# A change to a kernel

A Trainium2 kernel in Tile. Each change is traced through the code before it is run; then its result is given, and at the end why.

## The inputs

From the reference program:

~~~python
D_MODEL = 1024
BATCH = 1
SEQ = 1024
DEPTH = 2
N_A = DEPTH // 2
N_B = DEPTH - N_A
EXPAND = 2
A_WIDTH = EXPAND * D_MODEL
POOL_WINDOWS = (2, 4, 8, 16)
N_POOL_GROUPS = len(POOL_WINDOWS)
GROUP_WIDTH = A_WIDTH // N_POOL_GROUPS
HEAD_DIM = 64
N_HEADS = D_MODEL // HEAD_DIM
N_KV_HEADS = max(1, N_HEADS // 8)
GQA_GROUPS = N_HEADS // N_KV_HEADS
B_WIDTH = N_HEADS * HEAD_DIM
WINDOW = 128
BLOCK = 128
N_BUCKETS = 32
MAX_DISTANCE = 128
EPS = 1e-6
NEG_INF = -1e30
kernel_name = "yoco_pool_swa_sink_hybrid"
_drawn_inputs = setup_inputs
def setup_inputs(seed: int = 0) -> dict:
    key = jax.random.key(seed)
    ks = jax.random.split(key, 18)
    D, E, GW = D_MODEL, A_WIDTH, GROUP_WIDTH
    nrm = jax.random.normal
    f32 = jnp.float32
    return {
        "x": nrm(ks[0], (BATCH, SEQ, D), f32),
        "c": nrm(ks[1], (BATCH, D), f32),
        "norm_g": 1.0 + 0.05 * nrm(ks[2], (DEPTH, D), f32),
        "ada_w": 0.5 * D ** -0.5 * nrm(ks[3], (DEPTH, D, 3 * D), f32),
        "ada_b": 0.02 * nrm(ks[4], (DEPTH, 3 * D), f32),
        "a_w_in": D ** -0.5 * nrm(ks[5], (N_A, D, 2 * E), f32),
        "a_w_group": GW ** -0.5 * nrm(ks[6], (N_A, N_POOL_GROUPS, GW, GW), f32),
        "a_scale": 1.0 + 0.1 * nrm(ks[7], (N_A, E), f32),
        "a_w_out": E ** -0.5 * nrm(ks[8], (N_A, E, D), f32),
        "kv_norm_g": 1.0 + 0.05 * nrm(ks[9], (D,), f32),
        "kv_ada_w": 0.5 * D ** -0.5 * nrm(ks[10], (D, 2 * D), f32),
        "kv_ada_b": 0.02 * nrm(ks[11], (2 * D,), f32),
        "w_kv": D ** -0.5 * nrm(ks[12], (D, 2 * N_KV_HEADS * HEAD_DIM), f32),
        "b_w_in": D ** -0.5 * nrm(ks[13], (N_B, D, 2 * B_WIDTH), f32),
        "b_sinks": 0.5 * nrm(ks[14], (N_B, N_HEADS), f32),
        "b_w_out": B_WIDTH ** -0.5 * nrm(ks[15], (N_B, B_WIDTH, D), f32),
        "rel_bias": 0.5 * nrm(ks[16], (N_BUCKETS, N_HEADS), f32),
        "final_g": 1.0 + 0.05 * nrm(ks[17], (D,), f32),
    }
def setup_inputs(seed=0):
    import zlib
    import numpy as np
    out = dict(_drawn_inputs(seed))
    spreads = {}
    factors = {'norm_g': 3.9,
     'ada_b': 3.756,
     'a_scale': 2.896,
     'kv_norm_g': 8.0,
     'kv_ada_b': 8.0,
     'b_sinks': 64.0,
     'rel_bias': 3.267}
    for name, (base, spread) in spreads.items():
        noise = np.random.default_rng([zlib.crc32(name.encode()), seed]).standard_normal(out[name].shape)
        drawn = base * np.exp(spread * noise) if base else spread * noise
        out[name] = __import__('jax').numpy.asarray(drawn.astype(out[name].dtype))
    for name, factor in factors.items():
        out[name] = (out[name] * factor).astype(out[name].dtype)
    return out
~~~

## The kernel

This version passes the check below. Parts that the changes do not touch are left out, as marked.

~~~python
from contextlib import ExitStack
import numpy as np
import concourse.bacc as _bacc
import concourse.bass as bass
import concourse.tile as _tile
from concourse import mybir
from concourse.bass_utils import run_bass_kernel_spmd as _run
from concourse.masks import make_identity
from concourse._compat import with_exitstack
F32 = mybir.dt.float32
F32R = mybir.dt.float32r
AF = mybir.ActivationFunctionType
ALU = mybir.AluOpType
PSUM = bass.MemoryType.PSUM
P = 128
D = 1024
T = 1024
H = 512
KT = D // P
WINDOWS = (2, 4, 8, 16)
EPS = 1e-6
NEG = -1e30
PAD = 16
C_ADAB, C_NG, C_KVB, C_KVG, C_ASC, C_FG, C_SINK = 0, 48, 64, 80, 88, 104, 112
NPACK = 128
LAGS = (6.0, 6.0)
GAPS = (6.9, 6.9, 6.6, 6.6, 6.6, 6.6, 6.6, 6.6)
FIRST = 3.2
PREP = (2.6, 4.0, 2.5)
FINISH = (1.0, 0.5)
AFTER = (0.1, 0.8, 1.4)
STEP = (1.0, 1.75, 2.1)
LATE = 5
ADA = (0, 0, 0, 2, 4, 4, 4, 4, 4, 4, 1, 1, 1, 1, 0, 0)
STAGED = (0, 0, 0, 0, 0, 0, 1, 1, 2, 2, 1, 1, 1, 1, 1, 0)
ENDS = (0, 1, 3, 5, 7)
CONST_FILL = 44
SLOT_FILL = 32
@with_exitstack
def trunk(ctx, tc, xT, c, pack, ada_first, ada_rest, wu0_in, wg0_in, wa, wg, wao, wkv,
          wb, wbo, bias_in, outT):
    nc = tc.nc
    mm = nc.tensor.matmul
    cp = ctx.enter_context(tc.tile_pool(name="const", bufs=1))
    xp = ctx.enter_context(tc.tile_pool(name="xres", bufs=1))
    wp = ctx.enter_context(tc.tile_pool(name="wts", bufs=2))
    hp = ctx.enter_context(tc.tile_pool(name="hpool", bufs=8))
    sp = ctx.enter_context(tc.tile_pool(name="small", bufs=2))
    pp = ctx.enter_context(tc.tile_pool(name="psum", bufs=1, space=PSUM))
    kp = ctx.enter_context(tc.tile_pool(name="kept", bufs=1, space=bass.MemoryType.DRAM))
    BANKS = {"d": 4, "S": 2, "tp": 1, "o": 1}
    def bank(tag):
        return pp.tile([P, H], F32, tag=tag, name="ps_" + tag, bufs=BANKS[tag])
    pair_at = [1]
    def bank_pair():
        i = pair_at[0]
        pair_at[0] += 1
        return bank("d"), bank(("S", "tp", "S", "o")[i % 4])
    def half(q):
        return slice(q * H, (q + 1) * H)
    pk = cp.tile([P, NPACK], F32, name="pk")
    xt, xk = [], []
    def new_x():
        xt[:] = [xp.tile([P, 2, T], F32, tag="x", name="x", bufs=4) for _ in range(KT // 2)]
        xk[:] = [xt[k // 2][:, k % 2, :] for k in range(KT)]
    new_x()
    ident = cp.tile([P, P], F32, name="ident")
    make_identity(nc, ident)
    ones = cp.tile([P, 1], F32, name="ones")
    nc.vector.memset(ones, 1.0)
    invd = cp.tile([P, 1], F32, name="invd")
    nc.vector.memset(invd, 1.0 / D)
    mhalf = cp.tile([P, 8], F32, name="mhalf")
    nc.vector.memset(mhalf, -0.5)
    rcnt = cp.tile([P, 16], F32, name="rcnt")
    for i in range(16):
        nc.gpsimd.memset(rcnt[:, i:i + 1], float(np.float32(1.0) / np.float32(i + 1)))
    asch = cp.tile([P, 16], F32, name="asch")
    nsink = cp.tile([P, 16], F32, name="nsink")
    early = cp.tile([P, 1], F32, name="early")
    nc.scalar.activation(early, ones, AF.Exp)
    adac = cp.tile([P, 64], F32, name="adac")
    acol = cp.tile([P, 28], F32, name="acol")
    cp.tile([P, CONST_FILL], F32, name="fill")
    def split_w(raw):
        wh = wp.tile([P, 1024], F32R, tag="wh", name="wh")
        nc.scalar.copy(out=wh, in_=raw)
        wl = wp.tile([P, 1024], F32R, tag="wl", name="wl")
        nc.vector.tensor_sub(out=wl, in0=raw, in1=wh.bitcast(F32))
        return wh, wl
    def fetch(*srcs):
        r = []
        for src in srcs:
            r.append(wp.tile([P, 1024], F32, tag="raw", name="raw"))
            nc.sync.dma_start(r[-1], src)
        return r
    def load_w(src):
        return split_w(*fetch(src))
    kept_w, turns = {}, [0]
    def keep(key, hi, lo, queue=nc.sync):
        kept_w[key] = [kp.tile([P, 1024], F32, name="kw") for _ in range(2)]
        for dst, src in zip(kept_w[key], (hi, lo)):
            queue.dma_start(dst, src.bitcast(F32))
    def pair_tiles():
        tags = (("raw", "raw"), ("wh", "wl"), ("wh", "wl"))[turns[0] % 3]
        turns[0] += 1
        return [wp.tile([P, 1024], F32R, tag=t, name="w2") for t in tags]
    def rstd_stats(sq, n, more=None):
        st = bank("o")
        for i, t in enumerate((sq,) if more is None else (sq, more)):
            for j in range(n):
                mm(st[:, j:j + 1], t[:, j * P:(j + 1) * P], invd, start=i == 0 and j == 0,
                   stop=j == n - 1 and (i == 1 or more is None))
        v = sp.tile([P, 8], F32, tag="v", name="v")
        nc.vector.tensor_scalar_add(out=v[:, :n], in0=st[:, :n], scalar1=EPS)
        rs = sp.tile([P, 8], F32, tag="rs", name="rs")
        nc.gpsimd.tensor_tensor(out=rs[:, :n], in0=v[:, :n], in1=mhalf[:, :n], op=ALU.pow)
        return rs
    def rstd_spread(rs, n):
        bc = bank("tp")
        for j in range(n):
            mm(bc[:, j * P:(j + 1) * P], rs[:, j:j + 1].broadcast_to([P, P]), ident,
               start=True, stop=True)
        return bc
    sqh = [None, None]
    sq_t = {}
    def square_s(n, q):
        xs = xk[n][:, half(q)]
        if n == 0:
            sqh[q] = sp.tile([P, H], F32, tag="xn", name="sqh", bufs=5)
            nc.scalar.activation(sqh[q], xs, AF.Square)
        else:
            sq_t[n, q] = sp.tile([P, H], F32, tag="xn", name="sq", bufs=5)
            nc.scalar.activation(sq_t[n, q], xs, AF.Square)
    def square_a(n, q, add=None):
        if n:
            (add or nc.vector).tensor_add(out=sqh[q], in0=sqh[q], in1=sq_t.pop((n, q)))
    def square_add(n, q, add=None):
        square_s(n, q)
        square_a(n, q, add)
    def dense_mm(ps, w, off, acts, k, n):
        lh, ll = w[0][:, off + k * P:off + (k + 1) * P], w[1][:, off + k * P:off + (k + 1) * P]
        mm(ps, lh, acts(k, 0), start=k == 0, stop=False)
        mm(ps, lh, acts(k, 1), start=False, stop=False)
        mm(ps, ll, acts(k, 0), start=False, stop=k == n - 1)
    def passes(ps, w, off, acts, n, start=True, stop=True):
        for k in range(n):
            lh = w[0][:, off + k * P:off + (k + 1) * P]
            ll = w[1][:, off + k * P:off + (k + 1) * P]
            for s, (lhs, hl) in enumerate(((lh, 0), (lh, 1), (ll, 0))):
                for q, p in ps:
                    mm(p, lhs, acts(k, hl, q), start=start and k == 0 and s == 0,
                       stop=stop and k == n - 1 and s == 2)
    with ExitStack() as sa:
        ap = sa.enter_context(tc.tile_pool(name="apool", bufs=1))
        def tmp():
            return ap.tile([P, 2 * PAD + T], F32, tag="tmp", name="tmp", bufs=3)[:, :PAD + T]
        def unit(name, dtype=F32R, shape=(P, 2, 2, H)):
            return ap.tile(list(shape), dtype, tag="h", name=name, bufs=6)
        slots_at = []
        def slot(name):
            if not slots_at:
                slots_at.append(ap.tile([P, SLOT_FILL], F32, name="fill2"))
            return ap.tile([P, 2, H], F32R, tag="wo", name=name, bufs=4)
        dp = sa.enter_context(tc.tile_pool(name="dram", bufs=1, space=bass.MemoryType.DRAM))
        first_t = unit("first", F32, (P, 2, T))
        cact = ap.tile([P, T], F32, name="cact")
        nc.scalar.dma_start(cact[0:1, :], c)
        def ada_dot(raw, ca, col, bcol):
            nc.vector.tensor_tensor_reduce(
                out=raw, in0=raw, in1=ca, scale=0.5, scalar=pk[:, bcol:bcol + 1],
                op0=ALU.mult, op1=ALU.add, accum_out=adac[:, col:col + 1])
        rest_cols = ([(16 + i, C_ADAB + 16 + i) for i in range(8)]
                     + [(48 + i, C_KVB + i) for i in range(16)]
                     + [(24 + i, C_ADAB + 24 + i) for i in range(24)])
        rest_at = [0]
        def ada_step():
            if rest_at[0] < len(rest_cols):
                i = rest_at[0]
                raw = tmp()[:, :T]
                nc.sync.dma_start(raw, ada_rest[i])
                ada_dot(raw, cact, *rest_cols[i])
                rest_at[0] += 1
        def mod_scale(dst, sc, g, n=8):
            nc.vector.scalar_tensor_tensor(
                out=acol[:, dst:dst + n], in0=adac[:, sc:sc + n], scalar=1.0,
                in1=pk[:, g:g + n], op0=ALU.add, op1=ALU.mult)
        wgr = unit("wgr", F32, (P, 4, H))
        wgs = [hp.tile([P, 4, H], F32R, tag="h", name="wgs") for _ in range(2)]
        wus, w0 = [], [unit("w0") for _ in range(4)]
        second_t = ap.tile([P, 2, T], F32, tag="szu", name="second", bufs=1)
# ... lines 192 to 196 left out
        def fetch_c(ci, parts=(slice(0, T),)):
            nc.sync.dma_start(wgr[:, ci, :], wg0_in[ci])
            raws[ci] = wp.tile([P, 1024], F32, tag="raw", name="raw")
            for cols in parts:
                nc.sync.dma_start(raws[ci][:, cols], wu0_in[ci, :, cols])
        def fetch_x(q, ks):
            for k in ks:
                nc.sync.dma_start(xk[k][:, half(q)], xT[k * P:(k + 1) * P, half(q)])
        def fetch_ada(k):
            ads[k] = [wp.tile([P, T], F32, tag=t, name="ad") for t in ("wh", "wl")]
            for i in range(2):
                last = nc.sync.dma_start(ads[k][i], ada_first[k, :, i, :]).ins
            return last
        def split_wg(ci):
            nc.scalar.copy(out=wgs[0][:, ci, :], in_=wgr[:, ci, :])
            nc.gpsimd.tensor_sub(out=wgs[1][:, ci, :], in0=wgr[:, ci, :],
                                 in1=wgs[0][:, ci, :].bitcast(F32))
        def split_wu(ci, cols=slice(0, T)):
            if len(wus) <= ci:
                wus.append(hp.tile([P, 2, T], F32R, tag="h", name="wu"))
            w = wus[ci]
            nc.scalar.copy(out=w[:, 0, cols], in_=raws[ci][:, cols])
            nc.vector.tensor_sub(out=w[:, 1, cols], in0=raws[ci][:, cols],
                                 in1=w[:, 0, cols].bitcast(F32))
        def join_mm(m, ps, ci, passes=(0, 1, 2)):
            for s in passes:
                a, b = ((0, 0), (0, 1), (1, 0))[s]
                mm(ps, wus[ci][:, a, m * P:(m + 1) * P], wgs[b][:, ci, :],
                   start=ci == 0 and s == 0, stop=ci == 3 and s == 2)
        def joined_h(*ms):
            for m in ms:
                nc.scalar.copy(out=w0[m // 2][:, m % 2, 0, :], in_=jb[m])
        def joined_l(*ms):
            for m in ms:
                w = w0[m // 2][:, m % 2]
                nc.vector.tensor_sub(out=w[:, 1, :], in0=jb[m], in1=w[:, 0, :].bitcast(F32))
        def dots(k, i, gain=True):
            ada_dot(ads[k][i], cact, 8 * i + k, C_ADAB + 8 * i + k)
            if i and gain:
                gain_col(k)
        def gain_col(k):
            g = pk[:, C_NG + k:C_NG + k + 1]
            nc.scalar.activation(acol[:, k:k + 1], adac[:, 8 + k:9 + k], AF.Identity,
                                 bias=g, scale=g)
        blk, blk_k = {}, {}
        def block(k, q):
            c, i = k // 4, k % 4
            if (q, c) == (1, 0):
                if (k, q) not in blk_k:
                    t = slot("a21")
                    blk_k[k, q] = t[:, 0, :], t[:, 1, :]
            elif (k, q) not in blk_k:
                if (q, c, i // 2) not in blk:
                    blk[q, c, i // 2] = hp.tile([P, 2, 2, H], F32R, tag="h", name="ha")
                t = blk[q, c, i // 2]
                blk_k[k, q] = t[:, i % 2, 0, :], t[:, i % 2, 1, :]
            return blk_k[k, q]
        def first_parts(k, q):
            return (acol[:, k:k + 1], adac[:, k:k + 1], *block(k, q))
        def first_f(k, q):
            return xk[k][:, half(q)]
        def first_h(k, q):
            a, b, h, _ = first_parts(k, q)
            nc.vector.scalar_tensor_tensor(out=first_f(k, q), in0=first_f(k, q), scalar=a,
                                           in1=rbs[q], op0=ALU.mult, op1=ALU.mult)
            nc.scalar.activation(h, first_f(k, q), AF.Identity, bias=b, scale=1.0)
        def first_l(k, q):
            _, b, h, l = first_parts(k, q)
            nc.vector.scalar_tensor_tensor(out=l, in0=first_f(k, q), scalar=b,
                                           in1=h.bitcast(F32), op0=ALU.add, op1=ALU.subtract)
        psu = {}
        def first_mm(k, q, passes=(0, 1, 2)):
            if k == 0 and 0 in passes:
                for i in range(4):
                    psu[i, q] = bank(("d", ("tp", "o", "S", "S")[i])[q])
            order = [(s, i) for s in passes for i in range(4)]
            if (k, q) == (KT - 1, 1):
                order.sort(key=lambda e: e[1])
            for s, i in order:
                w, hl = ((0, 0), (1, 0), (0, 1))[s]
                mm(psu[i, q], w0[k // 2][:, k % 2, w, i * P:(i + 1) * P], block(k, q)[hl],
                   start=k == 0 and s == 0, stop=k == KT - 1 and s == 2)
        sq2 = [[t[:, 1, half(i)] for i in range(2)] for t in (first_t, second_t)]
        sqs = {}
        def squares(q, *ks):
            for n in ks:
                if n < 2:
                    sqs[n, q] = sq2[q][n]
                elif n % 2 == 0:
                    t = tmp()
                    sqs[n, q], sqs[n + 1, q] = t[:, half(0)], t[:, half(1)]
                nc.scalar.activation(sqs[n, q], xk[n][:, half(q)], AF.Square)
        def adds(q, *ks):
            for n in ks:
                s = sq2[q][n % 2]
                nc.vector.tensor_add(out=s, in0=s, in1=sqs[n, q])
        def fold(q):
            nc.vector.tensor_add(out=sq2[q][0], in0=sq2[q][0], in1=sq2[q][1])
            return sq2[q][0]
        ET = mybir.EngineType
        with tc.manual_schedule(engines={ET.PE, ET.Activation, ET.DVE, ET.Pool, ET.SP}):
            fetch_c(0, (half(0), half(1)))
            nc.sync.dma_start(pk, pack)
# ... lines 300 to 308 left out
            def warm(n):
                for _ in range(n):
                    mm(warm_bank[:, :P], ident, ident, start=True, stop=True)
            def join_all(ci, ms=range(6), s=(0, 1, 2)):
                for m in ms:
                    join_mm(m, jb[m], ci, s)
# ... lines 315 to 391 left out
            for k in (4, 1, 5, 2, 6, 3, 7):
                if k == 3:
                    first_raw = fetch(wa[16])
                if k != 4:
                    last_load = fetch_ada(k)
# ... lines 397 to 408 left out
        last = [next(i for i in reversed(traced) if i.engine == e)
                for e in (ET.Activation, ET.DVE, ET.Pool)] + [last_load]
        ring = [0]
        def next_bank():
            i = ring[0]
            ring[0] += 1
            return bank(("d", "tp", "d", "o", "d", "S", "d", "S")[i % 8])
        def gemm_full(w, off, acts, n):
            ps = next_bank(), next_bank()
            passes(list(enumerate(ps)), w, off, acts, n)
            return ps
        def shifted(name="u"):
            u = tmp()
            nc.gpsimd.memset(u[:, 0:PAD], 0.0)
            return u
        def pooled(g, u):
# ... lines 425 to 431 left out
            fix = ap.tile([P, 16], F32, tag="fix", name="fix", bufs=2)
# ... lines 433 to 442 left out
        def pool_split(g, ct, u):
            cur = pooled(g, u)
            p = pts[ct] = xp.tile([P, 2, T], F32R, tag="x", name="p", bufs=4)
            nc.scalar.copy(out=p[:, 0, :], in_=cur)
            nc.vector.tensor_sub(out=p[:, 1, :], in0=cur, in1=p[:, 0, :].bitcast(F32))
        sums_t = [[], [], [], []]
        def sum_part(i, j, hl):
            return sums_t[i][j // 2][:, j % 2, hl, :]
        def block_sums(j):
            if j % 2 == 0:
                for i in range(4):
                    sums_t[i].append(hp.tile([P, 2, 2, H], F32R, tag="h", name="hs") if i == 0
                                     else unit("hs"))
            f11, f21, f12, f22 = [first_f(4 * c + j, q) for c in range(2) for q in range(2)]
            b1, b2, bs = adac[:, j:j + 1], adac[:, 4 + j:5 + j], acol[:, 24 + j:25 + j]
# ... lines 458 to 462 left out
            for i, s, a, shift, b, op0, op1 in parts:
                if shift is None:
                    nc.vector.tensor_tensor(out=s, in0=a, in1=b, op=op1)
                else:
                    nc.vector.scalar_tensor_tensor(out=s, in0=a, scalar=shift, in1=b, op0=op0,
                                                   op1=op1)
# ... lines 469 to 472 left out
        def weight_blocks(raws):
            ws = [None] * 7
            def new(i):
                t = (wp.tile([P, 2, H], F32R, tag=("wh", "wl")[i in (1, 5)], name="ws")
                     if i in (0, 1, 4, 5) else slot("ws"))
                ws[i] = t
            for i in (0, 1, 2, 6, 3, 4, 5):
                new(i)
            full = lambda: sp.tile([P, H], F32, tag="xn", name="tw", bufs=5)
            b11, b21 = raws[0][:, half(0)], raws[0][:, half(1)]
            b12, b22 = raws[1][:, half(0)], raws[1][:, half(1)]
            def split(i, src):
                nc.scalar.copy(out=ws[i][:, 0, :], in_=src)
                nc.vector.tensor_sub(out=ws[i][:, 1, :], in0=src, in1=ws[i][:, 0, :].bitcast(F32))
            def diff(a, b):
                t = full()
                nc.vector.tensor_sub(out=t, in0=a, in1=b)
                return t
# ... lines 491 to 499 left out
            split(6, t4)
            return ws
        def product(ps, w, acts, start):
            for k in range(4):
                lh, ll = w[:, 0, k * P:(k + 1) * P], w[:, 1, k * P:(k + 1) * P]
                for s, (lhs, hl) in enumerate(((lh, 0), (lh, 1), (ll, 0))):
                    mm(ps, lhs, acts(k, hl), start=start and k == 0 and s == 0,
                       stop=k == 3 and s == 2, skip_group_check=True)
        def pair_products(ws, evac):
            b_acts = lambda q, c: lambda k, hl: block(4 * c + k, q)[hl]
            s_acts = lambda i: lambda k, hl: sum_part(i, k, hl)
            def seed(src):
                ps = next_bank()
                with tc.high_priority():
                    nc.scalar.copy(out=ps, in_=src)
                return ps
            a, e = next_bank(), next_bank()
            product(a, ws[0], b_acts(0, 0), True)
            b = seed(a)
            product(e, ws[1], s_acts(0), True)
            p5 = sp.tile([P, H], F32, tag="xn", name="p5", bufs=5)
            with tc.high_priority():
                nc.scalar.copy(out=p5, in_=e)
            product(a, ws[2], s_acts(1), False)
            c = seed(a)
            product(b, ws[3], b_acts(0, 1), False)
            evac(0, 0, b, None)
            product(a, ws[4], s_acts(2), False)
            d = seed(a)
            evac(1, 1, a, p5)
            product(c, ws[5], s_acts(3), False)
            evac(1, 0, c, p5)
            product(d, ws[6], b_acts(1, 1), False)
            evac(0, 1, d, None)
        def take_u(u, q, ps, more):
            dst = u[:, PAD + q * H:PAD + (q + 1) * H]
            if more is None:
                nc.scalar.copy(out=dst, in_=ps)
            else:
                nc.vector.tensor_add(out=dst, in0=ps, in1=more)
        def take_z(sz, q, ps, more):
            if more is not None:
                nc.vector.tensor_add(out=ps, in0=ps, in1=more)
            nc.scalar.activation(sz[:, half(q)], ps, AF.Tanh, scale=0.5)
            nc.vector.scalar_tensor_tensor(
                out=sz[:, half(q)], in0=sz[:, half(q)], scalar=1.0, in1=ps,
                op0=ALU.add, op1=ALU.mult)
        def residual(n, q, ps, col):
            xs = xk[n][:, half(q)]
            nc.vector.scalar_tensor_tensor(out=xs, in0=ps, scalar=adac[:, col + n:col + n + 1],
                                           in1=xs, op0=ALU.mult, op1=ALU.add)
        kept_g = [dp.tile([P, T], F32, name=f"kept_g{i}") for i in range(14)]
        kept_y = [dp.tile([P, T], F32, name=f"kept_y{i}") for i in range(4)]
        z_acts = lambda k, hl, q: block(k, q)[hl]
        def gated(i, ys, sz):
            gf = tmp()[:, :T] if ys[1] is None else ys[1]
            for q in range(2):
                nc.vector.scalar_tensor_tensor(
                    out=gf[:, half(q)], in0=ys[0][q], scalar=asch[:, i:i + 1],
                    in1=sz[:, half(q)], op0=ALU.mult, op1=ALU.mult)
            if i < 14:
                nc.sync.dma_start(kept_g[i], gf)
            return gf
        def sz_tile():
            return ap.tile([P, 2, T], F32, tag="szu", name="sz", bufs=1)
        def pool_first(i):
            u = shifted()
            for q in range(2):
                take_u(u, q, psu[i, q], None)
            nc.sync.dma_start(kept_y[i], pooled(0, u))
        gate_tiles = [None]
        def first_gate(d, w):
            ps = gemm_full(w, 0, z_acts, KT)
            if d % 2 == 0:
                gate_tiles[0] = sz_tile()
            sz = gate_tiles[0][:, d % 2, :]
            for q in range(2):
                take_z(sz, q, ps[q], None)
            y = tmp()[:, :T]
            nc.sync.dma_start(y, kept_y[d])
            gated(d, ([y[:, half(q)] for q in range(2)], y), sz)
        def plain_u(g, ct, w):
            ps = gemm_full(w, 0, z_acts, KT)
            u = shifted()
            for q in range(2):
                take_u(u, q, ps[q], None)
            pool_split(g, ct, u)
        def pair_w(kind, g, j):
            if kind == "Y":
                return load_w(wg[g, j])
            t = (16 if kind == "Z" else 0) + 4 * g + 2 * j
            return weight_blocks(fetch(wa[t], wa[t + 1]))
        steps = [("U", 1, 1)]
        for g in range(1, 4):
            if g > 1:
                steps += [("U", g, 0), ("U", g, 1)]
            steps += [("Z", g, 0), ("Y", g, 0), ("Z", g, 1), ("Y", g, 1)]
        with ExitStack() as after:
            for ins in last:
                after.enter_context(tc.issue_after(ins))
            with tc.manual_schedule(engines={ET.PE, ET.Activation, ET.DVE, ET.Pool}):
                w = split_w(*first_raw)
                pool_first(0)
                pool_first(1)
                for d in range(4):
                    nxt = load_w(wa[16 + d + 1] if d < 3 else wa[4])
                    if d in (1, 2):
                        pool_first(d + 1)
# ... lines 608 to 614 left out
        def split_g(k, raws):
            if k % 2 == 0:
                g_units[0] = hp.tile([P, 2, 2, H], F32R, tag="h", name="gh")
                if k < 12:
                    g_units[1] = unit("gh")
                elif k == 12:
                    g_units[1] = ap.tile([P, 2, 2, H], F32R, tag="szu", name="gh", bufs=1)
            for q in range(2):
                t = slot("gh") if q == 1 and k >= 14 else g_units[q][:, k % 2]
                g_parts[k, q] = t[:, 0, :], t[:, 1, :]
                nc.scalar.copy(out=t[:, 0, :], in_=raws[q])
                nc.vector.tensor_sub(out=t[:, 1, :], in0=raws[q], in1=t[:, 0, :].bitcast(F32))
        def gather(*ks):
            for k in ks:
                if k % 2 or k in (4, 6):
                    raws = [sp.tile([P, H], F32, tag="xn", name="gr", bufs=5) for _ in range(2)]
                    for q in range(2):
                        nc.sync.dma_start(raws[q], kept_g[k][:, half(q)])
                else:
                    raw = tmp()[:, :T]
                    nc.sync.dma_start(raw, kept_g[k])
                    raws = [raw[:, half(q)] for q in range(2)]
                split_g(k, raws)
        def again_x(*ks):
            for k in ks:
                for q in range(2):
                    nc.sync.dma_start(xk[k][:, half(q)], xT[k * P:(k + 1) * P, half(q)])
        with tc.manual_schedule(engines={ET.PE}):
            nxt = pair_w(*steps[0])
            for i, (kind, g, j) in enumerate(steps):
                w, nxt = nxt, pair_w(*steps[i + 1]) if i + 1 < len(steps) else None
                if kind == "U":
                    parts = []
                    pair_products(w, lambda *args: parts.append(args))
                    for t in (1, 0):
                        u = shifted()
                        for tt, q, ps, more in parts:
                            if tt == t:
                                take_u(u, q, ps, more)
                        pool_split(g, 2 * j + t, u)
                elif kind == "Z":
                    gate_tiles[0] = sz = sz_tile()
                    pair_products(w, lambda t, q, ps, more: take_z(sz[:, t, :], q, ps, more))
                    for _ in range(5 * j if g < 3 else 0):
                        ada_step()
                    if (g, j) == (3, 1):
                        gather(0, 1, 2, 3)
                else:
                    for t in range(2):
                        ps = gemm_full(w, t * 512, lambda k, hl, q: pts[k][:, hl, half(q)], 4)
                        gf = gated(4 * g + 2 * j + t, (ps, None), gate_tiles[0][:, t, :])
                        if (g, j) == (3, 1):
                            split_g(14 + t, [gf[:, half(q)] for q in range(2)])
                    for _ in range(2 if g < 3 else 0):
                        ada_step()
            def half_w(n, hf):
                return load_w(wao[n, hf])
            def g_acts(hf):
                return lambda k, hl, q: g_parts[8 * hf + k, q][hl]
            order = ([(0, 0), (1, 0), (0, 1), (1, 1)]
                     + [(n, hf) for n in range(2, KT) for hf in range(2)])
            ws, outs = {}, {}
            staged = [1, 8, 9, 2, 3, 10, 11, 4, 5, 12, 13]
            stage_hi = []
            def stage():
                i = staged.pop(0)
                raw = tmp()[:, :1024]
                nc.gpsimd.dma_start(raw, wb[i])
                hi = stage_hi[len(staged) % 2].rearrange("p a c -> p (a c)")
                nc.scalar.copy(out=hi, in_=raw)
                lo = raw.bitcast(F32R)
                nc.vector.tensor_sub(out=lo, in0=raw, in1=hi.bitcast(F32))
                keep(("b", i), hi, lo, nc.gpsimd)
            ws[0, 0] = half_w(0, 0)
            gather(4, 5, 6, 7)
            for i, (n, hf) in enumerate(order):
                if i + 1 < len(order):
                    ws[order[i + 1]] = half_w(*order[i + 1])
                if i == 0:
                    gather(8, 9)
                    new_x()
                    again_x(0)
                    gather(10, 11, 12, 13)
                elif i < 8:
                    again_x(i)
                qs = (0, 1) if n < LATE else (0,)
                if hf == 0:
                    outs[n] = [next_bank() for _ in qs]
                passes([(q, outs[n][q]) for q in qs], ws[n, hf], 0, g_acts(hf), KT,
                       hf == 0, hf == 1)
                for _ in range(ADA[i]):
                    ada_step()
                if STAGED[i] and not stage_hi:
                    stage_hi += [slot("stage") for _ in range(2)]
                for _ in range(STAGED[i]):
                    stage()
                if hf == 1:
                    for q in qs:
                        residual(n, q, outs[n][q], 16)
                    for q in qs:
                        square_add(n, q)
            assert rest_at[0] == len(rest_cols) and not staged
            mod_scale(8, 56, C_KVG)
            mod_scale(16, 32, C_NG + 8)
        late = list(range(LATE, KT))[::-1]
        def last_chunk(i):
            n, c = late[i // 4], i % 4
            if c == 0:
                got[n] = bank(("S", "d")[i // 4 % 2])
            passes([(1, got[n])], ws[n, c // 2], (c % 2) * 512,
                   lambda k, hl, q: g_parts[4 * c + k, q][hl], 4, c == 0, c == 3)
        class Modulated:
            def __init__(self, q, rb, a0, shift):
                self.q, self.rb, self.a0, self.shift, self.tiles = q, rb, a0, shift, []
                self.xn = {}
            def fold_h(self, k, f):
                if k % 2 == 0:
                    self.tiles.append(hp.tile([P, 2, 2, H], F32R, tag="h", name="hm"))
                a, b, h = self.args(k)
                self.xn[k] = f
                nc.vector.scalar_tensor_tensor(out=f, in0=xk[k][:, half(self.q)], scalar=a,
                                               in1=self.rb, op0=ALU.mult, op1=ALU.mult)
                nc.scalar.activation(h, f, AF.Identity, bias=b, scale=1.0)
            def fold_l(self, k):
                _, b, h = self.args(k)
                nc.vector.scalar_tensor_tensor(
                    out=self.tiles[k // 2][:, k % 2, 1, :], in0=self.xn.pop(k), scalar=b,
                    in1=h.bitcast(F32), op0=ALU.add, op1=ALU.subtract)
            def args(self, k):
                a, b = self.a0 + k, self.shift + k
                return acol[:, a:a + 1], adac[:, b:b + 1], self.tiles[k // 2][:, k % 2, 0, :]
            def __call__(self, k, i, q=0):
                return self.tiles[k // 2][:, k % 2, i, :]
        rb = slot("rb")[:, 0, :].bitcast(F32)
        hk0 = Modulated(0, rb, 8, 48)
        h10 = Modulated(0, rb, 16, 24)
        got = {}
        plan = []
        def at(t, f, *args):
            plan.append((t, len(plan), f, args))
        def put(k, f, *args):
            got[k] = f(*args)
        def step_h(m, k):
            if k % 2 == 0:
                got["xn"] = tmp()
            m.fold_h(k, got["xn"][:, half(k % 2)])
        def get_raw(key, src):
            lraw[key] = fetch(src)[0]
        def take_h(key):
            w = (ws if isinstance(key, tuple) else got)[key] = [
                wp.tile([P, 1024], F32R, tag=t, name=t) for t in ("wh", "wl")]
            nc.scalar.copy(out=w[0], in_=lraw[key])
        def take_l(key):
            w = (ws if isinstance(key, tuple) else got)[key]
            nc.vector.tensor_sub(out=w[1], in0=lraw.pop(key), in1=w[0].bitcast(F32))
            if key in again:
                keep(again[key], *w)
        lraw = {}
        again = {"wk": ("kv", 0), "wv": ("kv", 1), "wq": ("b", 0)}
        NT = 12 * 0.2157
        nl = 4 * len(late)
        weights = ([((n, hf), wao[n, hf]) for n in late[1:] for hf in range(2)]
                   + [("wk", wkv[0]), ("wv", wkv[1]), ("wq", wb[0])])
        for i, (key, src) in enumerate(weights):
            t = NT * 2 * (i + 1)
            at(t - 4 * NT + 1.31 if i > 1 else -1.0, get_raw, key, src)
            at(t + 0.05, take_h, key)
            at(t + 1.3, take_l, key)
        for i in range(nl):
            at(NT * i, last_chunk, i)
            if i % 4 == 3:
                t, n = NT * (i + 1), late[i // 4]
                at(t + AFTER[0], lambda n: residual(n, 1, got[n], 16), n)
                at(t + AFTER[1], square_s, n, 1)
                at(t + AFTER[2], square_a, n, 1)
        at(NT - 0.01, lambda: put("st", rstd_stats, sqh[0], 4))
        at(2 * NT - 0.01, lambda: nc.scalar.copy(out=rb, in_=rstd_spread(got["st"], 4)))
        for i in range(16):
# ... lines 793 to 795 left out
            at(t + STEP[2], m.fold_l, i % 8)
        for j, w in enumerate(("wk", "wv")):
            for k in range(KT):
                def kv_mm(j, k, w):
                    if k == 0:
                        got["ps" + w] = bank("d")
                    dense_mm(got["ps" + w], got[w], 0, hk0, k, KT)
                at(NT * nl + NT * 2 * j + NT / 4 * k, kv_mm, j, k, w)
        with tc.manual_schedule(engines={ET.PE, ET.Activation, ET.DVE, ET.Pool}):
            for _, _, f, args in sorted(plan, key=lambda e: e[:2]):
                f(*args)
    bp = ctx.enter_context(tc.tile_pool(name="bpool", bufs=1))
    bias = bp.tile([P, 16, P], F32, name="bias")
    nc.scalar.dma_start(bias, bias_in)
    tri = bp.tile([P, 2, P], mybir.dt.int8, name="tri")
# ... lines 811 to 813 left out
    KH = [bp.tile([P, T], F32R, name=f"KH{i}") for i in range(2)]
    KL = [bp.tile([P, T], F32R, name=f"KL{i}") for i in range(2)]
    VS = bp.tile([P, 16, 2, 64], F32R, name="VS")
    KSTEP = 3 * 0.2133
    def gemm_steps(w, off, acts, n, done, cols=H):
        ps = bank("d")[:, :cols]
        for k in range(n):
            dense_mm(ps, w, off, acts, k, n)
            yield KSTEP * cols / H
        done(ps)
    def keys(q, hk, ps=None):
        def done(ps):
            cols = half(q)
            for kv in range(2):
                a, b = slice(kv * 64, kv * 64 + 64), slice((1 - kv) * 64, (1 - kv) * 64 + 64)
                nc.scalar.copy(out=KH[kv][a, cols], in_=ps[a, :])
                nc.scalar.copy(out=KH[kv][b, cols], in_=ps[a, :])
                hs = KH[kv][a, cols].bitcast(F32)
                nc.vector.tensor_sub(out=KL[kv][a, cols], in0=ps[a, :], in1=hs)
                nc.vector.tensor_sub(out=KL[kv][b, cols], in0=ps[a, :], in1=hs)
        if ps is not None:
            return done(ps)
        return ("kv", 0), lambda w: gemm_steps(w, 0, hk, KT, done)
    vts = {}
    def values(q, hk, ps=None):
        def done(ps):
            vts[q] = bp.tile([P, H], F32, tag="ol", name="vt", bufs=1)
            nc.scalar.copy(out=vts[q], in_=ps)
        if ps is not None:
            return done(ps)
        return ("kv", 1), lambda w: gemm_steps(w, 0, hk, KT, done)
    def values_split(q):
        def run(w):
            ps = bank("d")
            for j in range(4):
                nc.tensor.transpose(ps[:, j * P:(j + 1) * P], vts[q][:, j * P:(j + 1) * P], ident)
            pv = ps.rearrange("p (s c) -> p s c", c=64)
            vh, vl = VS[:, q * 8:q * 8 + 8, 0, :], VS[:, q * 8:q * 8 + 8, 1, :]
            nc.scalar.copy(out=vh, in_=pv)
            nc.vector.tensor_sub(out=vl, in0=pv, in1=vh.bitcast(F32))
            yield 0.43
        return None, run
    qts, szs = {}, {}
    def queries(q, r, j, h1):
        def run(w):
            if j == 0:
                pool, tag, bufs = (bp, "q2", 2) if r < 2 else (hp, "h", 8)
                qts[q, r] = pool.tile([P, 2, 2, H], F32R, tag=tag, name="qt", bufs=bufs)
            qt = qts[q, r]
            def done(ps):
                for e in range(2):
                    a, b = slice(e * 64, e * 64 + 64), slice((1 - e) * 64, (1 - e) * 64 + 64)
                    nc.scalar.activation(qt[a, j, e, :], ps[a, :], AF.Copy, scale=0.125)
                    nc.vector.scalar_tensor_tensor(
                        out=qt[b, j, e, :], in0=ps[a, :], scalar=0.125,
                        in1=qt[a, j, e, :].bitcast(F32), op0=ALU.mult, op1=ALU.subtract)
            yield from gemm_steps(w, 0, h1, KT, done)
        return ("b", 2 * r + j), run
    def gates(q, r, j, h1):
        def run(w):
            if j == 0:
                szs[q, r, "tile"] = bp.tile([P, 2, H], F32, tag="szb", name="szb", bufs=2)
            sz = szs[q, r, "tile"]
            def done(ps):
                nc.scalar.activation(sz[:, j, :], ps, AF.Tanh, scale=0.5)
                nc.vector.scalar_tensor_tensor(out=sz[:, j, :], in0=sz[:, j, :], scalar=1.0,
                                               in1=ps, op0=ALU.add, op1=ALU.mult)
                if j == 1:
                    szs[q, r] = sz
            yield from gemm_steps(w, 0, h1, KT, done)
        return ("b", 8 + 2 * r + j), run
    done_blocks = set()
    def attend(q, r, b):
# ... lines 887 to 889 left out
        pt = bp.tile([P, 4, P + 8], F32, tag="P", name="pt", bufs=2)
        nc.gpsimd.tensor_copy(out=pt[:, :, P:P + 1],
                              in_=nsink[:, 4 * r:4 * r + 4].unsqueeze(2))
        nm = sp.tile([P, 4], F32, tag="nm", name="nm")
        den = sp.tile([P, 4], F32, tag="den", name="den")
        for j in range(2):
            s = bank("S").rearrange("p (e c) -> p e c", e=2)
            lo = 0 if b else P
            if b == 0:
                nc.vector.memset(s[:, :, :P], NEG)
# ... lines 900 to 924 left out
        cur = bp.tile([P, 2, H], F32R, tag="ph", name="cur", bufs=2)
# ... lines 926 to 928 left out
        if b:
            prev = bp.tile([P, 2, H], F32R, tag="pp", name="prev", bufs=1)
# ... lines 931 to 938 left out
        yield LAGS[1]
        while (q, r) not in szs:
            yield KSTEP
        sz = szs[q, r]
        o = bank("o")
        for x, (blk, ph) in enumerate(parts):
            v = VS[:, 2 * blk + kv].rearrange("p x c -> p (x c)")
            mm(o, v, ph[:, 0], start=x == 0, stop=False)
            mm(o, v, ph[:, 1], start=False, stop=x == len(parts) - 1)
        ol = bp.tile([P, H], F32, tag="ol", name="ol", bufs=1)
        nc.scalar.activation(ol[0:64, :], o[64:128, :], AF.Copy, scale=0.5)
        of = bp.tile([P, 2 * P], F32, tag="of", name="of", bufs=1)
# ... lines 951 to 955 left out
        of = of.rearrange("p (j c) -> p j c", c=P)
# ... lines 957 to 961 left out
    def out_part(q, part, n2):
        def run(w):
            acts = lambda k, i: qts[q, 2 * part + k // 2][:, k % 2, i, :]
            for i in range(2):
                n = 2 * n2 + i
                def done(ps):
                    residual(n, q, ps, 40)
                    if part == 1:
                        square_add(n, q, nc.gpsimd)
                yield from gemm_steps(w, i * 512, acts, 4, done)
        return ("o", part, n2), run
    def bare(f):
        def run(w):
            f()
            yield 0.1
        return None, run
    state = {}
    sqq = {}
    def out_quarter(c, n2):
        def run(w):
            acts = lambda k, i: qts[1, 2 + k // 2][:, k % 2, i, c * 256:(c + 1) * 256]
            for i in range(2):
                n = 2 * n2 + i
                xs = xk[n][:, H + c * 256:H + (c + 1) * 256]
                def done(ps):
# ... lines 987 to 989 left out
                    if n == 0:
                        sqq[c] = bp.tile([P, 2, 256], F32, tag="ol" if c else "rb1",
                                         name="sqq", bufs=1)
                    sq = sqq[c]
                    if n == 0:
                        nc.scalar.activation(sq[:, 0, :], xs, AF.Square)
                    else:
                        nc.scalar.activation(sq[:, 1, :], xs, AF.Square)
                        if n < KT - 1:
                            nc.vector.tensor_add(out=sq[:, 0, :], in0=sq[:, 0, :],
                                                 in1=sq[:, 1, :])
# ... lines 1001 to 1004 left out
    def load_any(key):
        stays = key[0] == "o" and key[1] == 1
        if stays:
            t = hp.tile([P, 2, T], F32R, tag="h", name="wo")
            w = t[:, 0, :], t[:, 1, :]
            last_w.append(w)
        else:
            w = pair_tiles()
        if key in kept_w:
            for dst, src in zip(w, kept_w[key]):
                nc.gpsimd.dma_start(dst, src)
        else:
            raw = bp.tile([P, 1024], F32, tag="raw1", name="raw1", bufs=2)
            nc.sync.dma_start(raw, (wb if key[0] == "b" else wbo)[key[1:]])
            nc.scalar.copy(out=w[0], in_=raw)
            nc.vector.tensor_sub(out=w[1], in0=raw, in1=w[0].bitcast(F32))
            if not stays:
                keep(key, *w)
        return w
    def stats_quarter(c):
        def f():
            state["rs"] = rstd_stats(sqq[c][:, 0, :], 2, sqq[c][:, 1, :])
        return bare(f)
    def finish(t0, n, gap):
        ts = slice(t0, t0 + n * P)
        def gen():
            bc = rstd_spread(state["rs"], n)[:, :n * P]
            if gap:
                rb = sp.tile([P, H], F32, tag="xn", name="rbf", bufs=5)
                nc.scalar.copy(out=rb[:, :n * P], in_=bc)
                bc = rb[:, :n * P]
            k0 = 0
            for k in range(KT):
                xs = xk[k][:, ts]
                if n == 4:
                    nc.vector.scalar_tensor_tensor(
                        out=xs, in0=xs, scalar=pk[:, C_FG + k:C_FG + k + 1], in1=bc,
                        op0=ALU.mult, op1=ALU.mult)
                else:
                    (nc.gpsimd if gap else nc.vector).tensor_mul(out=xs, in0=xs, in1=bc)
                if gap or k in ENDS:
                    rows = outT[k0 * P:(k + 1) * P, ts].rearrange("(a p) t -> p a t", p=P)
# ... lines 1047 to 1049 left out
        def f():
            if gap:
                push(clock[0], gen())
            else:
                for _ in gen():
                    pass
        return bare(f)
    def stats(q):
        def f():
            state["rs"] = rstd_stats(sqh[q], 4)
        return bare(f)
    def norm_second():
        state["rb"] = bp.tile([P, H], F32, tag="rb1", name="rb1", bufs=1)
        nc.scalar.copy(out=state["rb"], in_=rstd_spread(state["rs"], 4))
# ... lines 1064 to 1068 left out
    def push(t, gen):
        events.append((t, len(done_events), gen))
        done_events.append(0)
        events.sort(key=lambda e: e[:2])
    done_events = []
    def advance():
        t, _, gen = events.pop(0)
        lag = next(gen, None)
        if lag is not None:
            push(max(clock[0], t) + lag, gen)
    def start(q, r, gap):
        def f():
            t = max(clock[0] + FIRST, last_start[0] + gap)
            for b in range(4):
                push(t + gap * b, attend(q, r, 4 * q + b))
            last_start[0] = t + gap * 3
        return bare(f)
    def prepare(m, ks, gap):
        def gen():
            if m.rb is None:
                m.rb = state["rb"]
            for k in ks:
                m.fold_h(k, sp.tile([P, H], F32, tag="xn", name="xn", bufs=5))
                m.fold_l(k)
                yield gap
        return bare(lambda: push(clock[0], gen()))
    def ready(q, part):
        def f():
            need = {(q, r, 4 * q + b) for r in (2 * part, 2 * part + 1) for b in range(4)}
            while not need <= done_blocks:
                advance()
        return bare(f)
    def project(q, r, h1, gap, after_first=()):
        return [queries(q, r, 0, h1), *after_first, queries(q, r, 1, h1), start(q, r, gap),
                gates(q, r, 0, h1), gates(q, r, 1, h1)]
    def project_out(q, part):
        return [ready(q, part)] + [out_part(q, part, n2) for n2 in range(4)]
    keys(0, hk0, got["pswk"])
    values(0, hk0, got["pswv"])
    specs = [
# ... lines 1109 to 1124 left out
        project_out(1, 0)[4],
        ready(1, 1),
        *[out_quarter(0, n2) for n2 in range(4)],
        out_quarter(1, 0), stats_quarter(0), out_quarter(1, 1), finish(H, 2, FINISH[1]),
        out_quarter(1, 2), out_quarter(1, 3),
        stats_quarter(1), finish(H + 256, 2, 0),
    ]
    with tc.manual_schedule(engines={mybir.EngineType.PE}):
        srcs = [i for i, sp_ in enumerate(specs) if sp_[0] is not None]
        loaded = {srcs[0]: got["wq"], srcs[1]: load_any(specs[srcs[1]][0])}
        for i, (src, run) in enumerate(specs):
            if src is not None:
                nxt = srcs.index(i) + 2
                if nxt < len(srcs):
                    loaded[srcs[nxt]] = load_any(specs[srcs[nxt]][0])
            for cost in run(loaded.pop(i, None)):
                clock[0] += cost
                while events and events[0][0] <= clock[0]:
                    advance()
        while events:
            advance()
def t5_slot_buckets():
    n = (np.arange(128)[:, None] - np.arange(128)[None, :]) % 128
    large = 16 + (np.log(np.maximum(n, 1) / 16) / np.log(128 / 16) * 16).astype(np.int32)
    return np.where(n < 16, n, np.minimum(large, 31)).astype(np.int32)
def kernel(x, c, norm_g, ada_w, ada_b, a_w_in, a_w_group, a_scale, a_w_out,
# ... lines 1151 to 1155 left out
    def cols(v):
        return v.reshape(-1, P).T
    pack = ct(np.concatenate([
        cols(ada_b), cols(norm_g), cols(f(kv_ada_b)), cols(f(kv_norm_g)), cols(f(a_scale)),
        cols(f(final_g)), np.repeat(f(b_sinks).reshape(1, 16), P, axis=0)], axis=1))
    at0 = ada_w[0].T.reshape(3, KT, P, D)
    at1 = ada_w[1].T.reshape(24, P, D)
    kvt = f(kv_ada_w).T.reshape(16, P, D)
    w_in, w_g, w_o = f(a_w_in)[0], f(a_w_group)[0], f(a_w_out)[0]
    ntile = lambda w: w.reshape(w.shape[0] // P, P, w.shape[1] // P, P).transpose(2, 1, 0, 3)
    arrays = dict(
# ... lines 1167 to 1174 left out
        wg=ct(w_g.reshape(4, 4, P, 2, 2, P).transpose(0, 3, 2, 4, 1, 5)).reshape(4, 2, P, 1024),
        wao=ct(w_o.reshape(2, 8, P, 8, P).transpose(3, 0, 2, 1, 4)).reshape(8, 2, P, 1024),
        wkv=ct(ntile(f(w_kv))).reshape(2, P, 1024),
        wb=ct(ntile(f(b_w_in)[0])).reshape(16, P, 1024),
# ... lines 1179 to 1184 left out
    aps = [nc.dram_tensor(k, a.shape, mybir.dt.from_np(a.dtype), kind="ExternalInput").ap()
           for k, a in arrays.items()]
    out = nc.dram_tensor("out", (D, T), F32, kind="ExternalOutput").ap()
    with _tile.TileContext(nc) as tc:
        trunk(tc, *aps, out)
    if not nc.is_finalized():
        nc.finalize()
    r = _run(nc, [arrays], core_ids=[0])
    return ct(r.results[0]["out"].T).reshape(1, T, D)
~~~

## The check

Each version is built for the chip and then run in the instruction-level simulator with its race detector on. The run must end, and the outputs must be finite and agree with the reference within bounds. A version can fail by a data race, a semaphore race, a deadlock, NaN or inf, wrong values, a read of memory that it has not written, or a refusal by the build. The simulator fills memory that was never written with NaN and refuses most reads of bytes that still belong to an earlier tile. Tile gives a tile its slot at its first write; tiles of one tag take their slots in the order in which the code first writes them, while other ready work may be reordered; a deadlock over slots is found when the kernel is built.

## Change 1, to the kernel above

~~~diff
--- before.py
+++ after.py
@@ -32,7 +32,8 @@
 STEP = (1.0, 1.75, 2.1)
 LATE = 5
 ADA = (0, 0, 0, 2, 4, 4, 4, 4, 4, 4, 1, 1, 1, 1, 0, 0)
-STAGED = (0, 0, 0, 0, 0, 0, 1, 1, 2, 2, 1, 1, 1, 1, 1, 0)
+BESIDE = 6
+STAGED = (0, 0, 0, 0, 0, 0, 1, 2, 2, 1, 1, 1, 1, 1, 1, 0)
 ENDS = (0, 1, 3, 5, 7)
 CONST_FILL = 44
 SLOT_FILL = 32
@@ -675,44 +676,63 @@
                      + [(n, hf) for n in range(2, KT) for hf in range(2)])
             ws, outs = {}, {}
             staged = [1, 8, 9, 2, 3, 10, 11, 4, 5, 12, 13]
-            stage_hi = []
-            def stage():
+            def stage_load():
                 i = staged.pop(0)
                 raw = tmp()[:, :1024]
                 nc.gpsimd.dma_start(raw, wb[i])
-                hi = stage_hi[len(staged) % 2].rearrange("p a c -> p (a c)")
+                return i, raw, stage_hi[len(staged) % 2].rearrange("p a c -> p (a c)")
+            def stage_split(i, raw, hi):
                 nc.scalar.copy(out=hi, in_=raw)
                 lo = raw.bitcast(F32R)
                 nc.vector.tensor_sub(out=lo, in0=raw, in1=hi.bitcast(F32))
                 keep(("b", i), hi, lo, nc.gpsimd)
             ws[0, 0] = half_w(0, 0)
             gather(4, 5, 6, 7)
-            for i, (n, hf) in enumerate(order):
-                if i + 1 < len(order):
-                    ws[order[i + 1]] = half_w(*order[i + 1])
+            def out_half(i):
+                n, hf = order[i]
+                qs = (0, 1) if n < LATE else (0,)
+                if hf == 0:
+                    outs[n] = [next_bank() for _ in qs]
+                passes([(q, outs[n][q]) for q in qs], ws[n, hf], 0, g_acts(hf), KT,
+                       hf == 0, hf == 1)
+                if hf == 1:
+                    for q in qs:
+                        residual(n, q, outs[n][q], 16)
+                    for q in qs:
+                        square_add(n, q)
+            for i in range(BESIDE):
+                ws[order[i + 1]] = half_w(*order[i + 1])
                 if i == 0:
                     gather(8, 9)
                     new_x()
                     again_x(0)
                     gather(10, 11, 12, 13)
-                elif i < 8:
+                else:
                     again_x(i)
-                qs = (0, 1) if n < LATE else (0,)
-                if hf == 0:
-                    outs[n] = [next_bank() for _ in qs]
-                passes([(q, outs[n][q]) for q in qs], ws[n, hf], 0, g_acts(hf), KT,
-                       hf == 0, hf == 1)
                 for _ in range(ADA[i]):
                     ada_step()
-                if STAGED[i] and not stage_hi:
-                    stage_hi += [slot("stage") for _ in range(2)]
+                out_half(i)
+        with tc.manual_schedule(engines={ET.PE, ET.Activation, ET.DVE, ET.Pool, ET.SP}):
+            stage_hi = [slot("stage") for _ in range(2)]
+            raw = fetch(wao[order[BESIDE + 1]])
+            loaded = []
+            for i in range(BESIDE, len(order)):
+                if i + 1 < len(order):
+                    ws[order[i + 1]] = split_w(*raw)
+                if i + 2 < len(order):
+                    raw = fetch(wao[order[i + 2]])
+                if i < KT:
+                    again_x(i)
+                ready, loaded = loaded, []
                 for _ in range(STAGED[i]):
-                    stage()
-                if hf == 1:
-                    for q in qs:
-                        residual(n, q, outs[n][q], 16)
-                    for q in qs:
-                        square_add(n, q)
+                    loaded.append(stage_load())
+                for _ in range(ADA[i]):
+                    ada_step()
+                for r in ready:
+                    stage_split(*r)
+                out_half(i)
+            for r in loaded:
+                stage_split(*r)
             assert rest_at[0] == len(rest_cols) and not staged
             mod_scale(8, 56, C_KVG)
             mod_scale(16, 32, C_NG + 8)
~~~

### Trace

1. The diff, hunk by hunk.
 - Constants: `BESIDE = 6` is new. `STAGED` moves one staging from trip 9 to trip 7.
 - `stage()` becomes `stage_load()` (tile of tag "tmp", Pool-queue DMA from `wb[i]`, choice of `stage_hi` buffer) and `stage_split()` (Activation copy, DVE subtract, two Pool-queue DMAs to DRAM through `keep`).
 - The loop body becomes `out_half(i)`: banks from `next_bank`, `passes`, `residual`, `square_add`.
 - Trips 0 to 5 stay under `manual_schedule(engines={ET.PE})`. `ada_step` now comes before the matmuls.
 - Trips 6 to 15 move under a manual schedule of PE, Activation, DVE, Pool and SP. Weights are fetched one trip ahead of their split (tags "raw", "wh", "wl"). The stage loads precede `ada_step`, and the splits of the previous trip's loads follow it.
 - `stage_hi` takes two "wo" slots at the start of that block. A final loop splits any leftover loads.

2. Counts. The new `STAGED` holds 1 at index 6, 2 at 7, 2 at 8, and 1 at each of 9 to 14: 1+2+2+6 = 11. `staged` lists 11 tiles, so `pop(0)` never meets an empty list and `not staged` holds. The printed `ada_step` calls are 5*j for g = 1, 2 (10), 2 for each of four Y steps (8), and the sum of `ADA`: 2 + 6*4 + 4 = 30. The total is 48, and `rest_cols` has 8+16+24 = 48. Before trip 7 the calls made are 18+2+4+4+4 = 32, so all four steps of trip 7 do real work by the printed lines. Lines 608 to 614 are left out, but their shape does not enter this sum, which already closes at 48.

3. Weight tiles. Trip 5 calls `half_w(*order[6])`, so `ws[order[6]]` exists for `out_half(6)`. Then `raw = fetch(wao[order[BESIDE + 1]])` fetches order[7]. Trip 6 splits it into `ws[order[7]]`, then fetches order[8]. Trip 14 splits order[15] and fetches nothing; trip 15 does neither. `fetch` returns a one-entry list, and `split_w(*raw)` unpacks it. Can the two "wh" slots block? At trip 7 the split for order[8] needs the slot of `ws[order[6]]`, whose matmuls were issued in trip 6 on PE. Those need only tiles split earlier. The "raw" slot of order[7] is freed by the trip 6 split, ahead of any fetch that needs it again. No cycle comes from these tags.

4. Names. `stage_load` reads `stage_hi` when it is called, after the new block assigns it. `ready` and `loaded` become ordinary variables here. `def ready(q, part)` and `loaded = {...}` rebind them before their later uses, and `for r in ready` runs before any `ready` function is needed. No unset name.

5. The "wo" slots. There are four. `split_g(14, ...)` and `split_g(15, ...)` hold two for q == 1, and `stage_hi` takes the other two. The slots used by `weight_blocks` are read by products issued before. The alternation at the first loads is: pop leaves 10, buffer 0 (load A); pop leaves 9, buffer 1 (B); pop leaves 8, buffer 0 (C). C's Activation copy into buffer 0 comes in the trip after A's `keep`, so the write waits on an earlier-issued DMA. This closes.

6. The "tmp" slots: `tag="tmp", name="tmp", bufs=3`. Each `stage_load` takes one by `nc.gpsimd.dma_start(raw, wb[i])`. It is held until `keep(("b", i), hi, lo, nc.gpsimd)` has read `lo`, which is `raw.bitcast(F32R)`. Each `ada_step` takes one by `nc.sync.dma_start(raw, ada_rest[i])` and gives it back after the DVE `tensor_tensor_reduce`. Question: do three suffice at every point now that a load spans two trips?

7. Trip 6 by hand. `ready` = [], and one load, A (`wb[1]`), takes one slot. Four ada steps share the other two: each SP load is followed by a DVE dot that needs only that load, `cact` and a column of `pk`. Nothing is split, and `out_half(6)` follows. With slots taken from whichever is free, trip 6 passes. A still holds its slot.

8. Trip 7 by hand. `ready, loaded = loaded, []` gives `ready` = [A]. `STAGED[7]` = 2, so B (`wb[8]`) and C (`wb[9]`) are loaded. Their first writes come before those of the trip's ada tiles, by the tag's order. Live tiles of tag "tmp" are now A, B and C: three of three. Next comes `for _ in range(ADA[i])` with `ADA[7]` = 4. The first ada tile has to get a slot for its SP load.

9. Who can free one? A's slot needs `stage_split(A)`: `nc.scalar.copy(out=hi, in_=raw)`, then `nc.vector.tensor_sub(out=lo, ...)`, then the Pool DMA of `lo`. Those lines run in `for r in ready`, after the ada loop. DVE is in the manual schedule, so its program order is kept: the four `ada_dot` instructions stand ahead of A's `tensor_sub`. B and C are split only in trip 8, later still on the same queue.

10. Could the scheduler lift A's subtract over the dots? The engine set names DVE, Activation, Pool and SP, so neither the dot nor the SP load can be put behind anything to make room. The Trainium skill's PSUM page states that the VectorE queue is strict FIFO, so the engine does not pass the blocked dot either. The cycle is: ada load waits for a "tmp" slot; the slot waits for A's outgoing DMA; that waits for A's DVE subtract; that waits in order behind the ada dot; the dot waits for the ada load. It is closed with no timing involved.

11. Could an earlier release break it? Activation may run A's copy ahead of DVE, but that is only one reader of A's tile. The subtract both reads and overwrites it, and `keep` reads it afterwards. If slots were instead handed out in strict rotation, A's slot would already be asked for by trip 6's third ada tile, with the same kind of cycle. Neither way of handing out slots escapes.

12. The old code for comparison of mechanism: `stage()` loaded, split and kept one tile before the next request, and only PE was pinned, so no stage tile had to outlive a later ada dot on DVE. The change removes both properties. Trip 8 would repeat the fault: B and C are held, and two more loads are asked for before either is split. There the Pool queue itself blocks, because the second load precedes `keep` of B.

13. Remaining places. `again_x(6)` and `again_x(7)` write `xk` tiles whose previous tenants' readers are issued earlier. `out_half` reads `ws[order[i]]` and `g_parts` set before, and its `residual` needs `xk[n]` with n = i // 2 or less in the later trips, already loaded. After trip 15 `loaded` is empty, because `STAGED[15]` is 0.

14. Weighing. Indices, counts, weight slots and "wo" slots close. The "tmp" tag does not: in trip 7 three staged tiles fill three slots while four ada steps stand before the split that would free one, on engines whose order is pinned. This is certain on every schedule and is met when slots are assigned in the build, before any value is computed. The forecast is a deadlock over slots.

Verdict before the run: it deadlocks (chance of passing: 4 in 100).

### Result

The version deadlocked.

~~~text
DeadlockException: Deadlock detected!
Tile tmp_3941 (needed by I-3942, InstDMACopy from kernel.py::182) is waiting for a slot of tag 'tmp' (without tag= or offset=, a tile's tag is its name) of pool 'apool' (bufs=3); all of that tag's slots are held by tmp_3865, tmp_3937, tmp_3939.
If the tiles on a line above must be live at the same time, raise bufs= for their tag or give some of them another tag.
  line 1208, in kernel: with _tile.TileContext(nc) as tc:
~~~

## Trying a fix

Steps 8 to 10 found this: the waiting tmp_3941 is trip 7's first `ada_step` tile, I-3942 its load, and tmp_3865, tmp_3937 and tmp_3939 are A, B and C. Splitting before the new loads also cures step 12's trip 8 cycle, which splitting merely before `ada_step` would leave.

~~~diff
--- before.py
+++ after.py
@@ -725,10 +725,10 @@
                     again_x(i)
                 ready, loaded = loaded, []
+                for r in ready:
+                    stage_split(*r)
                 for _ in range(STAGED[i]):
                     loaded.append(stage_load())
                 for _ in range(ADA[i]):
                     ada_step()
-                for r in ready:
-                    stage_split(*r)
                 out_half(i)
             for r in loaded:
~~~

At most two staged tiles now outlive a trip, so one of three "tmp" slots always serves the ada steps. Each split needs only earlier loads, and its `keep` precedes the new loads on the Pool queue. Counts and buffer alternation stay the same. The remaining risk is a second fault, hidden so far, in the pinned SP, Activation or DVE order, or in the "wo" slots; the printed lines show none. Chance of passing: 86 in 100.

The patched version passed the check.

The pass confirms that splitting before the new loads clears the "tmp" deadlock and that the check finds no second fault in the patched version; the patched version was not run on a chip. It cures the fault. It keeps each load one trip ahead of its own split, but the new loads now follow the older tiles' `keep` on the Pool queue, and the ada dots follow those tiles' splits on DVE. "Each split needs only earlier loads" is false: C's split also needs A's `keep` to have read the shared `stage_hi` buffer. Trip 8's cycle was never run alone.

## Why change 1 failed

The rule is that a slot of a full tag passes on only after the last use of the tile in it, and that for at least one of the held slots that last use must not be ordered behind the request for a slot. The tag's `bufs=3` and the manual schedule's engine set bring it to bear here. Before the change `stage()` loaded, split and kept one tile before the next request, and only PE was pinned, so no staged tile was held across pinned ada dots.

On a chip. The build stops while the instructions are being ordered, so no program exists and nothing reaches a chip.

The trace in hindsight. Steps 8 to 10 decided it, and they hold. The message also settles step 11: slots were not handed out in strict rotation, since the wait did not come at trip 6's third ada tile. Step 12 named a second block in trip 8, where one slot is free but two loads precede the split of B. The failing build never reached it, and the patched version does not have it, because B and C are split before those loads.

To carry over. When a load is moved ahead of its split under a manual schedule that pins an engine on the way to the tile's last use, here DVE or Pool, count per trip the tiles of the tag still held plus those newly loaded. Then check that the instruction freeing one does not stand behind a request for the same tag that needs its slot, whether that request is another user's or a further load of the same kind.
